# A change to a kernel

A Trainium2 kernel in raw Bass. Each change is traced through the code before it is run; then its result is given, and at the end why.

## The inputs

From the reference program:

~~~python
D_MODEL = 1024
BATCH = 1
SEQ = 256
DEPTH = 2
CHUNK = 64
N_MIXERS = 2
D_FF = 256 * ((8 * D_MODEL // 3 + 255) // 256)
RMS_EPS = 1e-6
L2_EPS = 1e-6
SC_WIDTH = 3
GDN_HEAD_DIM = 128
GDN_K_HEADS = D_MODEL // 128
GDN_V_HEADS = 2 * GDN_K_HEADS
GDN_KEY_DIM = GDN_K_HEADS * GDN_HEAD_DIM
GDN_VAL_DIM = GDN_V_HEADS * GDN_HEAD_DIM
GDN_CONV_WIDTH = 4
GDN_CONV_DIM = 2 * GDN_KEY_DIM + GDN_VAL_DIM
GDN_IN_DIM = GDN_CONV_DIM + GDN_VAL_DIM + 2 * GDN_V_HEADS
N_SC_LAYERS = (DEPTH + 1) // 2
N_GDN_LAYERS = DEPTH // 2
N_NORMS = 6
DEPTH_2 = 1
NSA_HEADS = 8
NSA_KV_HEADS = 2
NSA_HEAD_DIM = 64
NSA_GROUP = NSA_HEADS // NSA_KV_HEADS
NSA_WIDTH = NSA_HEADS * NSA_HEAD_DIM
CMP_BLOCK = 32
CMP_STRIDE = 16
SLC_BLOCK = 64
SLC_TOPK = 16
WINDOW = 512
Q_BLOCK = 128
FORCE_SCORE = 1e4
NEG_INF = -1e30
RWKV_HEADS = 8
RWKV_HEAD_DIM = 64
RWKV_WIDTH = RWKV_HEADS * RWKV_HEAD_DIM
DECAY_RANK = 64
ICLR_RANK = 64
VRES_RANK = 32
GATE_RANK = 128
LNX_EPS = 1e-5 * RWKV_HEAD_DIM
EPS = 1e-6
def setup_inputs(seed=0):
    out = dict(first_inputs(seed))
    for name, value in second_inputs(seed + 1).items():
        if name != "x":
            out[name + "_2"] = value
    return out
def setup_inputs(seed=0):
    import zlib
    import numpy as np
    out = dict(_drawn_inputs(seed))
    spreads = {}
    factors = {'gdn_dt_bias': 53.976,
     'gdn_norm_w': 4.634,
     'qk_gain_2': 8.0,
     'cmp_pe_2': 7.28,
     'rwkv_w_up_2': 4.495,
     'rwkv_k_k_2': 34.162,
     'rwkv_k_a_2': 3.441,
     'rwkv_ln_w_2': 3.864,
     'rwkv_ln_b_2': 23.71,
     'gdn_a_log': 8.0}
    for name, (base, spread) in spreads.items():
        noise = np.random.default_rng([zlib.crc32(name.encode()), seed]).standard_normal(out[name].shape)
        drawn = base * np.exp(spread * noise) if base else spread * noise
        out[name] = __import__('jax').numpy.asarray(drawn.astype(out[name].dtype))
    for name, factor in factors.items():
        out[name] = (out[name] * factor).astype(out[name].dtype)
    return out
~~~

## The kernel

This version passes the check below. Parts that the changes do not touch are left out, as marked.

~~~python
from contextlib import ExitStack
import numpy as np
import concourse.bass as bass
from concourse import mybir
F32 = mybir.dt.float32
F32R = mybir.dt.float32r
ALU = mybir.AluOpType
ACT = mybir.ActivationFunctionType
AX = mybir.AxisListType
P = 128
SEQ = 256
TB = SEQ // P
# ... lines 13 to 20 left out
ROWS = 2
RAWS, HIGHS = 10, 6
AHEAD = HIGHS - 1
GW = 512
def column_rows(ins):
    def rows(ap):
# ... lines 27 to 43 left out
def weight_groups(ins):
    g = []
    def halves(name, w, off, step, n, piece, k):
# ... lines 47 to 155 left out
def build(nc, ins, out, stages):
# ... lines 157 to 160 left out
    def add_tiles(gi, k0, k1):
        rows = groups[gi][4] if groups[gi][3] < GW // 4 and len(groups[gi][2]) == 1 else ROWS
# ... lines 163 to 184 left out
    with ctx:
# ... lines 186 to 206 left out
        ident = sb("ident", [P, P])
# ... lines 208 to 238 left out
        acc0, acc1, tr, aux = ([p[:, i, :] for i in range(2)] for p in pairs)
        acc = [acc0, acc1]
        banks = acc0 + acc1 + aux
# ... lines 242 to 286 left out
        class Carve:
            def __init__(self, start, size):
                self.at, self.end = start, start + size
# ... lines 290 to 300 left out
        place, earlier, count = [], [], [0] * 6
# ... lines 302 to 329 left out
        def at_acc(gi, tb):
            return banks[place[gi][tb]]
# ... lines 332 to 345 left out
        def load(sp, t):
# ... lines 347 to 357 left out
            rows = w.rearrange("(k p) c -> p k c", p=P)[:, k0:k0 + kn, :]
            for h in range(2):
                if len(cols) == 2:
                    sp.dma_start(dst[:, :, h * piece:(h + 1) * piece], rows[:, :, cols[h]:cols[h] + piece]).then_inc(landed[t % RAWS], 16)
                else:
                    ks = slice(h * kn // 2, (h + 1) * kn // 2)
                    sp.dma_start(dst[:, ks, :], rows[:, ks, cols[0]:cols[0] + n]).then_inc(landed[t % RAWS], 16)
# ... lines 365 to 388 left out
        def tile_products(pe, t, tb, xa, xb, before=None):
# ... lines 390 to 411 left out
        def products(pe, gi, xa, xb, before=None, at_=None, then=None, at2=None, then2=None):
# ... lines 413 to 419 left out
        def turned_products(pe, gi, two, then={}, second_pair=None):
            k = groups[gi][4]
            for i, t in enumerate(tiles_of[gi]):
# ... lines 423 to 426 left out
                for c in range(4):
# ... lines 428 to 430 left out
                    for kk in range(kn):
                        cols = slice(kk * GW + c * P, kk * GW + (c + 1) * P)
                        nc.tensor.matmul(o, high[t % HIGHS][:, cols], xhl[:, k0 + kk, :, :].rearrange("p two t -> p (two t)"), start=(k0 + kk == 0), stop=False)
                    for kk in range(kn):
                        cols = slice(kk * GW + c * P, kk * GW + (c + 1) * P)
# ... lines 436 to 454 left out
        def last_products(pe, gi, s, xa, xb, before=None, then={}, skip=0):
# ... lines 456 to 472 left out
        def keep_clock(pe, count, bank=aux[1]):
            for _ in range(count):
                nc.tensor.matmul(bank[:, 0:P], ident[:, :], ones[:, :], start=True, stop=True)
        def turn_x(pe, s, tb, h):
# ... lines 477 to 482 left out
            for i in range(4):
                mm = nc.tensor.transpose(tr[u % 2][:, i * P:(i + 1) * P], res[:, tb, (4 * h + i) * P:(4 * h + i + 1) * P], ident[:, :])
# ... lines 485 to 633 left out
        def transpose_prod(pe, gi, u):
# ... lines 635 to 637 left out
            for c in range(2):
                for tb in range(TB):
                    mm = nc.tensor.transpose(tr[u % 2][:, c * SEQ + tb * P:c * SEQ + (tb + 1) * P],
                                             prod[gi % 2][tb][:, c * P:(c + 1) * P], ident[:, :])
# ... lines 642 to 651 left out
        def hidden_low(dve, g, u, hhc):
            dve.wait_ge(hh_ready, hhc + g + 1)
            fh, fl = (x[:, :, :].rearrange("p c t -> p (c t)") for x in (hh, hl))
            s = slice(g * 512, (g + 1) * 512)
            nc.vector.tensor_tensor(fl[:, s], tr[u % 2][:, :], fh[:, s].bitcast(F32), ALU.subtract).then_inc(tr_free[u % 2], 1)
        FG = FC // 2
        class Ffn:
            factor, half_first = 0.5, False
            def __init__(self, name, g0, vector):
                self.name, self.g0, self.gain = name, g0, vector
                self.up, self.out = first[name + "_up"], first[name + "_down"]
                self.head = self.up
                self.n, self.norm, self.sil, self.hhc = plan["pre"], plan["post"], plan["sil"], plan["hhc"]
                self.norm_unit = plan["unit"]
                self.unit = plan["unit"] + DC // 2
                self.unscaled = plan["ffn"]
                plan["ffn"] += 1
                plan["pre"] += 1
                plan["post"] += 1
                plan["unit"] += DC // 2 + (2 if self.n else 4)
                plan["sil"] += 2
                plan["hhc"] += 1
# ... lines 674 to 679 left out
            def factors_pe(self, pe):
# ... lines 681 to 683 left out
                for tb in range(TB):
                    mm = nc.tensor.transpose(tr[u % 2][:, tb * P:(tb + 1) * P], prs[:, tb:tb + 1].broadcast_to([P, P]), ident[:, :])
# ... lines 686 to 805 left out
        class ShortConv:
            factor, half_first, unscaled = 1.0, True, None
            def __init__(self):
                self.cv, self.b, self.out = first["sc_cv"], first["sc_b"], first["sc_out"]
                self.head = self.cv
                self.n, self.norm = plan["pre"], plan["post"]
                self.norm_unit = plan["unit"]
                self.unit = plan["unit"] + DC // 2
                plan["pre"] += 1
                plan["post"] += 1
                self.sil = plan["sil"]
                plan["sil"] += 8
                plan["unit"] += DC // 2 + 4 + 4
                self.g0 = lambda c: vcol("norm_g", 2 * DC + c)
            def sp(self, sp):
                gain_sp(sp, self.norm, ins["norm_g"][0, 3, :])
            def turn_y(self, pe, v):
# ... lines 823 to 827 left out
                for c in range(2):
                    for tb in range(TB):
                        mm = nc.tensor.transpose(
                            tr[u % 2][:, c * SEQ + tb * P:c * SEQ + (tb + 1) * P],
                            prod[(self.b + g) % 2][tb][:, (2 * h + c) * P:(2 * h + c + 1) * P], ident[:, :])
# ... lines 833 to 928 left out
            def pool(self, pool, nxt):
                for u in range(4):
                    pool.wait_ge(sc_hh, u + 1)
                    nc.gpsimd.tensor_tensor(hl[:, 2 * u:2 * u + 2, :].rearrange("p c t -> p (c t)"), y_fm[u % 2],
                                            hh[:, 2 * u:2 * u + 2, :].rearrange("p c t -> p (c t)").bitcast(F32),
                                            ALU.subtract).then_inc(sc_hl, 1)
                between_pool(pool, self, nxt)
# ... lines 936 to 943 stand in the diff
                self.u_psum = sem(tag + "_u_psum")
                self.t_psum = sem(tag + "_t_psum")
                self.u_ready = sem(tag + "_u_ready")
                self.t_ready = sem(tag + "_t_ready")
            def nth(self, r, l, h, levels):
                return len(self.parts) * (r * levels + l) + h + 1
            def all_done(self, r):
                return 2 * len(self.parts) * self.levels * (r + 1)
            def second(self, m, l):
                return m.rearrange("p j (k two b) -> p j k two b", two=2, b=1 << l)[:, :, :, 1, :]
            def tiles(self, h):
                for i, j in enumerate(self.parts[h]):
                    for f in range(2):
                        yield i, j, f, slice(64 * f, 64 * f + 64), slice(64 * (i % 2), 64 * (i % 2) + 64)
            def pool(self, pool, r):
                U = self.U(r)
                nc.gpsimd.tensor_copy(U[:, :, :], eye[:, :].unsqueeze(1).broadcast_to([P, U.shape[1], 64])).then_inc(self.identity, 1)
            def turned_bank(self, h, i):
                return self.bt[h][i // 8], i % 8 * 64
            def start_pe(self, pe, r, h):
                A = self.A(r)
                for i, j, f, rows, _ in self.tiles(h):
                    bank, o = self.turned_bank(h, i)
                    mm = nc.tensor.matmul(bank[rows, o:o + 64], A[rows, j, rows], ident[rows, rows], start=True, stop=True)
# ... lines 968 to 973 stand in the diff
                return mm
            def x_pe(self, pe, r, l, h):
                A, U = self.A(r), self.U(r)
                pe.wait_ge(self.u_ready, 2 * self.nth(r, l - 1, h, self.levels))
                self.turn_pe(U, h).then_inc(self.t_psum, 1)
                for i, j, f, rows, turned in self.tiles(h):
                    mm = nc.tensor.matmul(self.bx[h][f][turned, i // 2 * 32:(i // 2 + 1) * 32], A[rows, j, rows], self.second(U[:, :, :], l)[rows, j], start=True, stop=True)
                mm.then_inc(self.x_psum, 1)
            def u_pe(self, pe, r, l, h):
                pe.wait_ge(self.x_ready, 2 * self.nth(r, l, h, self.levels))
                pe.wait_ge(self.t_ready, self.nth(r, l - 1, h, self.levels - 1))
                for i, j, f, rows, turned in self.tiles(h):
                    mm = nc.tensor.matmul(self.bx[h][i % 2][rows, 256 + i // 2 * 32:256 + (i // 2 + 1) * 32], self.T[turned, j // 2, f, :],
                                          self.X[turned, f, j // 2, :], start=True, stop=True)
                mm.then_inc(self.u_psum, 1)
# ... lines 989 to 995 stand in the diff
            def x_dve(self, dve, r, l, h):
                p = self.parts[h]
                n = len(p) // 2
                mask = lvmask[:, l, :].unsqueeze(1).broadcast_to([P, n, 32])
                dve.wait_ge(self.x_psum, self.nth(r, l, h, self.levels))
                for f in range(2):
                    nc.vector.tensor_tensor(self.X[:, f, p[0] // 2:p[0] // 2 + n, :], self.bx[h][f][:, 0:n * 32].rearrange("p (j c) -> p j c", j=n), mask,
                                            ALU.mult).then_inc(self.x_ready, 1)
            def u_dve(self, dve, r, l, h):
                p, b = self.parts[h], 1 << l
                n = len(p) // 2
                dve.wait_ge(self.u_psum, self.nth(r, l - 1, h, self.levels - 1))
                for q in range(2):
                    u = self.second(self.U(r)[:, p[0] + q:p[-1] + 1:2, :], l)
                    d = self.bx[h][q][:, 256:256 + n * 32].rearrange("p (j k b) -> p j k b", j=n, b=b)
                    nc.vector.tensor_tensor(u, u, d, ALU.subtract).then_inc(self.u_ready, 1)
            def start_dve(self, dve, r, h):
                p = self.parts[h]
                n = len(p) // 2
                dve.wait_ge(self.x_psum, self.nth(r, 0, h, self.levels))
                for q in range(2):
                    for i in range(0, len(p), 8):
                        m = min(8, len(p) - i) // 2
                        x = nc.vector.tensor_tensor(self.X[:, q, p[i] // 2:p[i] // 2 + m, :],
                                                    self.bt[h][i // 8][:, 0:m * 128].rearrange("p (j q c) -> p j q c", q=2, c=64)[:, :, q, 1:64:2],
# ... lines 1021 to 1023 left out
                dve.wait_ge(self.x_ready, 2 * self.nth(r, 0, h, self.levels))
                for q in range(2):
                    u = self.U(r)[:, p[0] + q:p[-1] + 1:2, 1:64:2]
                    nc.vector.tensor_tensor(u, u, self.X[:, q, p[0] // 2:p[0] // 2 + n, :], ALU.subtract).then_inc(self.u_ready, 1)
        class GatedDelta:
# ... lines 1029 to 1041 left out
            def __init__(self):
# ... lines 1043 to 1075 left out
                self.A = [c(f"gdn_A{i}", [8, P]) for i in range(2)]
                self.T, self.X, self.X6 = c("gdn_T", [4, 2, 64]), c("gdn_X", [2, 4, 32]), c("gdn_X6", [4, 64])
# ... lines 1078 to 1089 left out
                self.U = c("gdn_U", [8, P])
# ... lines 1091 to 1145 left out
                self.g_o_psum = sem("gdn_o_psum")
                self.g_o_half = sem("gdn_o_half")
                self.g_o_ready = sem("gdn_o_ready")
                self.g_osq_ready = sem("gdn_osq_ready")
                self.g_ored = sem("gdn_ored")
                self.g_oms = sem("gdn_oms")
                self.g_orn_ready = sem("gdn_orn_ready")
                self.g_o_normed = sem("gdn_o_normed")
                self.g_o_gated = sem("gdn_o_gated")
                self.g_zhh = sem("gdn_zhh")
                self.inv = Inverse("gdn_inv", (range(8),), 6, lambda r: self.A[r % 2], lambda r: self.Uc[r % 2], self.T, self.X,
                                   ((aux[0],),), ((aux[1], banks[3]),))
                self.g_last_t = sem("gdn_last_t")
                self.g_last_x = sem("gdn_last_x")
                self.g_last_u = sem("gdn_last_u")
                self.g_last_t_ready = sem("gdn_last_t_ready")
                self.g_last_x_ready = sem("gdn_last_x_ready")
                self.g_U_corner = sem("gdn_U_corner")
                self.g_U_diag = sem("gdn_U_diag")
            def sp(self, sp):
                gain_sp(sp, self.norm, ins["norm_g"][1, 3, :])
            def small_sp(self, sp):
                if self.norm:
# ... lines 1169 to 1188 left out
            def turn_gates_pe(self, pe):
# ... lines 1190 to 1193 left out
                for tb in range(TB):
                    mm = nc.tensor.transpose(aux[1][:, 64 + tb * n:64 + (tb + 1) * n], self.sq[0][0:n, tb * P:(tb + 1) * P],
                                             ident[0:n, 0:n])
# ... lines 1197 to 1241 left out
            def pairs_pe(self, pe, s):
                if s < 8:
# ... lines 1244 to 1248 left out
                    for c in range(2):
                        for tb in range(TB):
                            mm = nc.tensor.transpose(tr[u % 2][:, c * SEQ + tb * P:c * SEQ + (tb + 1) * P],
                                                     prod[s // 2 % 2][tb][:, (2 * (s % 2) + c) * P:(2 * (s % 2) + c + 1) * P], ident[:, :])
                    mm.then_inc(tr_ready, 1)
                if s >= 2:
# ... lines 1255 to 1262 left out
                    for tb in range(TB):
                        for c in range(2):
                            mm = nc.tensor.transpose(self.back_bank(p)[:, tb * 256 + c * P:tb * 256 + (c + 1) * P],
                                                     self.channels(p)[:, c, tb * P:(tb + 1) * P], ident[:, :])
# ... lines 1267 to 1277 left out
            def back_act(self, act, p):
                bank = self.back_bank(p)
# ... lines 1280 to 1282 left out
                nc.scalar.activation(self.sq[p % 2][:, :], bank[:, :], ACT.Square).then_inc(self.g_sq_ready, 1)
                if p >= 4:
                    nc.scalar.activation(self.kt[:, :, 2 * (p - 4):2 * (p - 4) + 2, :], bank[:, :].rearrange("p (t c d) -> p t c d", t=TB, c=2),
# ... lines 1286 to 1301 left out
            def norms_dve(self, dve, p):
                dst, B = (self.s_qs, p) if p < 4 else (self.s_ks, p - 4)
                heads, vheads = slice(2 * B, 2 * B + 2), slice(4 * B, 4 * B + 4)
                dve.wait_ge(self.g_sq_ready, p + 1)
                nc.vector.tensor_reduce(dst[:, :, heads], self.sq[p % 2][:, :].rearrange("p (t c d) -> p t c d", t=TB, c=2), AX.X,
# ... lines 1307 to 1330 left out
            def value_in_pe(self, pe, s):
# ... lines 1332 to 1340 left out
                for c in range(2):
                    for tb in range(TB):
                        mm = nc.tensor.transpose(banks[2][:, c * SEQ + tb * P:c * SEQ + (tb + 1) * P],
                                                 prod[s // 2 % 2][tb][:, (2 * (s % 2) + c) * P:(2 * (s % 2) + c + 1) * P], ident[:, :])
                mm.then_inc(self.g_v_psum, 1)
            def value_in_act(self, act, s):
# ... lines 1347 to 1349 left out
                for c in range(2):
                    nc.scalar.activation(self.cv[s % 2][:, c * SEQ:(c + 1) * SEQ], banks[2][:, c * SEQ:(c + 1) * SEQ],
                                         ACT.Copy, scale=vcol("gdn_conv", 3 * 32 + 2 * s + c)).then_inc(self.g_tap3, 1)
            def value_taps_dve(self, dve, s):
                dve.wait_ge(self.g_tap3, 2 * s + 2)
                for k in range(1, 4):
                    for c in range(2):
# ... lines 1357 to 1359 left out
                        x = nc.vector.scalar_tensor_tensor(o, banks[2][:, c * SEQ:(c + 1) * SEQ - k],
# ... lines 1361 to 1365 left out
            def value_back_pe(self, pe, s):
                pe.wait_ge(self.g_silu, s + 1)
                for tb in range(TB):
                    for c in range(2):
                        mm = nc.tensor.transpose(banks[2][:, tb * 256 + c * P:tb * 256 + (c + 1) * P],
                                                 self.cv[s % 2][:, c * SEQ + tb * P:c * SEQ + (tb + 1) * P], ident[:, :])
                mm.then_inc(self.g_t2, 1)
            def value_back_dve(self, dve, s):
# ... lines 1374 to 1377 left out
                nc.vector.tensor_tensor(self.vb[:, :, h:h + 2, :], banks[2][:, :].rearrange("p (t c d) -> p t c d", t=TB, c=2), rn,
# ... lines 1379 to 1543 left out
            def pool(self, pool, nxt):
                self.spread_pool(pool, 0)
                self.inv.pool(pool, 0)
                self.mask_pool(pool, 0)
                self.key_root_pool(pool)
                for R in range(self.NB + 1):
                    if R + 1 < self.NB:
# ... lines 1551 to 1554 left out
                        self.inv.pool(pool, R + 1)
# ... lines 1556 to 1610 left out
            def inverse_pe(self, pe, B, i):
                if i == 0:
# ... lines 1613 to 1617 left out
                    self.inv.start_pe(pe, B, 0)
                elif i < 11:
                    (self.inv.x_pe if i % 2 else self.inv.u_pe)(pe, B, (i + 1) // 2, 0)
# ... lines 1621 to 1624 left out
            def inverse_act(self, act, B, i):
                if i < 11 and i % 2:
                    self.inv.t_act(act, B, (i + 1) // 2, 0)
# ... lines 1628 to 1630 left out
            def inverse_dve(self, dve, B, i):
                if i == 0:
                    self.inv.start_dve(dve, B, 0)
                elif i < 11:
                    (self.inv.x_dve if i % 2 else self.inv.u_dve)(dve, B, (i + 1) // 2, 0)
# ... lines 1636 to 1766 left out
            def decay_act(self, act, B):
                act.wait_ge(self.g_D_psum, 2 * B + 1)
                for a in range(2):
                    nc.scalar.activation(self.A[B % 2][:, 4 * a:4 * a + 4, :].rearrange("p j s -> p (j s)"), tr[a][:, :], ACT.Exp).then_inc(self.g_D_ready, 1)
            def decay_turned_pe(self, pe, B):
                pe.wait_ge(self.g_D_ready, 2 * B + 2)
                for a in range(2):
                    for j in range(4):
                        mm = nc.tensor.transpose(tr[a][:, j * P:(j + 1) * P], self.A[B % 2][:, 4 * a + j, :], ident[:, :])
# ... lines 1776 to 1785 left out
            def grams_pe(self, pe, B):
                pe.wait_ge(self.g_DT_ready, 2 * B + 2)
                pe.wait_ge(self.g_silu, 5 + B)
                for a in range(2):
                    for tb in range(TB):
                        kf = self.kf[:, 2 * B + a, tb * P:(tb + 1) * P]
                        qf = self.qf[:, 2 * B + a, tb * P:(tb + 1) * P]
                        c = slice((2 * a + tb) * P, (2 * a + tb + 1) * P)
# ... lines 1794 to 1796 left out
            def grams_dve(self, dve, B):
# ... lines 1798 to 1800 left out
                for j in range(8):
                    a, v, tb = j // 4, j // 2 % 2, j % 2
                    A = self.A[B % 2][:, j, :]
                    nc.vector.scalar_tensor_tensor(
                        A, tr[0][:, (2 * a + tb) * P:(2 * a + tb + 1) * P], self.s_br2[:, tb, 4 * B + 2 * a + v:4 * B + 2 * a + v + 1],
                        A, ALU.mult, ALU.mult).then_inc(self.g_A_ready, 1)
# ... lines 1807 to 1813 left out
            def last_x_pe(self, pe, B):
                lo, hi = slice(0, 64), slice(64, 128)
                A, Uc = self.A[B % 2], self.Uc[B % 2]
                pe.wait_ge(self.inv.u_ready, self.inv.all_done(B))
                self.inv.turn_pe(Uc, 0).then_inc(self.g_last_t, 1)
                for j in range(8):
                    turned = slice(64 * (j % 2), 64 * (j % 2) + 64)
                    mm = nc.tensor.matmul(aux[1][turned, j // 2 * 64:(j // 2 + 1) * 64], A[hi, j, lo], Uc[hi, j, :], start=True, stop=True)
                mm.then_inc(self.g_last_x, 1)
            def last_u_pe(self, pe, B):
                pe.wait_ge(self.g_last_t_ready, B + 1)
                pe.wait_ge(self.g_last_x_ready, B + 1)
                for j in range(8):
                    turned = slice(64 * (j % 2), 64 * (j % 2) + 64)
                    mm = nc.tensor.matmul((aux[1], banks[3])[j % 2][0:64, 256 + j // 2 * 64:256 + (j // 2 + 1) * 64], self.T[turned, j // 2, 0, :],
                                          self.X6[turned, j // 2, :], start=True, stop=True)
                mm.then_inc(self.g_last_u, 1)
            def last_act(self, act, B):
                act.wait_ge(self.g_last_t, B + 1)
                nc.scalar.activation(self.T[:, :].rearrange("p j f c -> p (j f c)"), aux[0][:, :], ACT.Copy).then_inc(self.g_last_t_ready, 1)
            def last_x_dve(self, dve, B):
                dve.wait_ge(self.g_last_x, B + 1)
                nc.vector.tensor_copy(self.X6[:, :, :].rearrange("p j c -> p (j c)"), aux[1][:, 0:256]).then_inc(self.g_last_x_ready, 1)
            def last_u_dve(self, dve, B):
                dve.wait_ge(self.g_last_u, B + 1)
                dve.wait_ge(self.g_U_diag, 2 * B + 2)
                for q in range(2):
                    nc.vector.tensor_scalar(self.U[0:64, q:8:2, 64:128], (aux[1], banks[3])[q][0:64, 256:512].rearrange("p (j c) -> p j c", c=64),
                                            -1.0, None, ALU.mult).then_inc(self.g_U_corner, 1)
            def last_diag_act(self, act, B):
                if B:
                    act.wait_ge(self.g_v1_psum, B)
                act.wait_ge(self.inv.u_ready, self.inv.all_done(B))
                for f in range(2):
                    nc.scalar.activation(self.U[:, :, 64 * f:64 * f + 64], self.Uc[B % 2][:, :, :], ACT.Copy,
                                         scale=lohi[:, f:f + 1]).then_inc(self.g_U_diag, 1)
            def values0_pe(self, pe, B):
# ... lines 1851 to 1859 left out
                for v in range(4):
                    mm = nc.tensor.matmul(tr[0][:, v * P:(v + 1) * P], self.U[:, 2 * v, :], self.vb[:, 0, 4 * B + v, :], start=True, stop=True)
# ... lines 1862 to 1904 left out
            def values1_pe(self, pe, B):
                pe.wait_ge(self.g_r_ready, 4 * B + 4)
                for v in range(4):
                    mm = nc.tensor.matmul(tr[0][:, v * P:(v + 1) * P], self.U[:, 2 * v + 1, :], self.vt[:, v, :], start=True, stop=True)
# ... lines 1909 to 1935 left out
            def mean_dve(self, dve, B):
                heads = slice(4 * B, 4 * B + 4)
                for tb in range(TB):
                    dve.wait_ge(self.g_osq_ready, 2 * B + tb + 1)
                    dve.wait_ge(self.g_qe_ready, 1)
                    nc.vector.tensor_reduce(self.oss[:, tb, heads], self.vn[:, tb], AX.X, ALU.add).then_inc(self.g_ored, 1)
# ... lines 1942 to 1944 left out
            def root_pool(self, pool, B):
                heads = slice(4 * B, 4 * B + 4)
# ... lines 1947 to 1961 left out
            def turn_pe(self, pe, B, h):
# ... lines 1963 to 1966 left out
                for c in range(2):
                    for tb in range(TB):
                        mm = nc.tensor.transpose(tr[u % 2][:, c * SEQ + tb * P:c * SEQ + (tb + 1) * P],
                                                 self.vb[:, tb, 4 * B + 2 * h + c, :], ident[:, :])
# ... lines 1971 to 1983 left out
        class Steps:
            def __init__(self, name, order):
                self.sem, self.order, self.n = sem(name), order, 0
                self.at = {x: i + 1 for i, x in enumerate(order)}
# ... lines 1988 to 1993 left out
        class Mixer:
# ... lines 1995 to 1997 left out
            def __init__(self):
# ... lines 1999 to 2037 left out
                self.bt, self.kt, self.vt = (c(f"rw_{x}t", [TB, 512]) for x in "bkv")
# ... lines 2039 to 2059 left out
                self.nm, self.sm, self.inv_, self.coef = (c("mix_" + x, [2, 4]) for x in ("nm", "sum", "inv", "coef"))
# ... lines 2061 to 2066 left out
                self.A = slab_("rw_A", [16, P], 0)
# ... lines 2068 to 2070 left out
                self.X = at("rw_X", [P, 2, 8, 32], arena_at + 12 * K)
                self.U = at("rw_U", [P, 16, ND], gate_at)
                self.T = slab_("rw_T", [8, 2, ND], 40)
# ... lines 2074 to 2076 left out
                self.RM = at("rw_RM", [P, NH, ND], gain_at)
                self.M = at("rw_M", [P, 4, ND], gain_at + 2 * K)
                self.y = slab_("rw_y", [TB, NH, ND], 0)
                self.ysq = slab_("rw_ysq", [TB, NH, ND], 36)
                self.yf = slab_("rw_yf", [4, SEQ], 28)
                self.onh = slab_("mix_onh", [4, SEQ], 20, F32R)
                self.onl = slab_("mix_onl", [4, SEQ], 24, F32R)
                self.orh = slab_("mix_orh", [4, SEQ], 4, F32R)
# ... lines 2085 to 2091 stand in the diff
                if self.post:
                    sp.wait_ge(res_ready, 4 * (self.post - 1))
                for c in range(2):
                    for a in range(2):
                        sp.dma_start(self.w1[64 * a:64 * a + 64, c], ins["cmp_w1_2"][0, c].rearrange("(l two) d e -> two d l e", two=2)[a]).then_inc(self.w1_in, 16)
            def small_sp(self, sp):
                if self.post:
                    sp.wait_ge(res_ready, 4 * self.post)
# ... lines 2100 to 2107 left out
            def turn(self, pe, u, src):
                free_unit(pe, u)
                for c in range(2):
                    for tb in range(TB):
                        mm = nc.tensor.transpose(tr[u % 2][:, c * SEQ + tb * P:c * SEQ + (tb + 1) * P], src(c, tb), ident[:, :])
# ... lines 2113 to 2117 left out
            def turn_z(self, pe):
                self.bank_done(pe, self.kv)
                for c in range(2):
                    u = self.uc + c
                    free_unit(pe, u)
                    for g in range(2):
                        for tb in range(TB):
                            src = prod[self.kv % 2][tb][:, c * P + 64 * g:c * P + 64 * g + 64]
                            o = g * SEQ + tb * P
                            nc.tensor.matmul(tr[u % 2][0:64, o:o + P], src, ident[:, :], start=True, stop=True)
                            if tb == 0:
                                mm = nc.tensor.matmul(tr[u % 2][64:128, o:o + P - 1], src, ident[:, 1:P], start=True, stop=True)
                            else:
                                mm = nc.tensor.matmul(tr[u % 2][64:128, o - 1:o + P - 1], src, ident[:, :], start=True, stop=True)
# ... lines 2132 to 2316 left out
            def heads_norm(self, dve, name, sq, at_, n, f, eps):
                nc.vector.tensor_reduce(self.nst[:, :, at_:at_ + n], sq.rearrange("p t (h d) -> p t h d", d=ND),
                                                    AX.X, ALU.add).then_inc(self.DV.sem, self.DV.one(name + "red"))
# ... lines 2320 to 2322 left out
            def dve(self, dve, nxt):
# ... lines 2324 to 2336 left out
                for a in range(2):
                    r = slice(64 * a, 64 * a + 64)
# ... lines 2339 to 2393 left out
                def y_low(u):
                    v = self.uy + u
                    dve.wait_ge(AC.sem, AC.at["y_high", u])
                    s_ = slice(2 * u, 2 * u + 2)
# ... lines 2398 to 2449 left out
            def nsa_pe(self, pe):
# ... lines 2451 to 2478 left out
                for tb in range(TB):
                    for c in range(4):
                        o = (tb * 4 + c) * 16
                        for g in range(2):
                            r = slice(64 * g, 64 * g + 64)
# ... lines 2484 to 2487 left out
                for u in range(8):
# ... lines 2489 to 2499 left out
                    for g in range(2):
                        s_, bank = self.S[u % 2][g], (tr[0], aux[1])[g]
                        if u < 2:
                            nc.tensor.transpose(bank[:, 3 * P:4 * P], self.cs[:, u, 4 * g:4 * g + 4, :].rearrange("p h n -> p (h n)"), ident[:, :])
                        for k in range(3):
                            mm = nc.tensor.transpose(bank[:, k * P:(k + 1) * P], s_[:, k * P:(k + 1) * P], ident[:, :])
# ... lines 2506 to 2509 left out
            def values_pe(self, pe, c):
# ... lines 2511 to 2517 left out
                for tb in range(TB):
                    o = (c % 2) * SEQ + tb * P
                    n = 2 * tb + 3
                    for i in range(n):
                        for g in range(2):
                            r = slice(64 * g, 64 * g + 64)
# ... lines 2524 to 2530 left out
            def scores_pe(self, pe, u):
# ... lines 2532 to 2537 left out
                for tb in range(TB):
                    for g in range(2):
                        r = slice(64 * g, 64 * g + 64)
# ... lines 2541 to 2552 left out
            def nsa_act(self, act):
# ... lines 2554 to 2577 left out
                for u in range(8):
# ... lines 2579 to 2590 left out
                    for g in range(2):
                        bank = (tr[0], aux[1])[g]
                        if u < 2:
                            nc.scalar.activation(self.PTc[u][:, g * P:(g + 1) * P], bank[:, 3 * P:4 * P], ACT.Copy).then_inc(AC.sem, AC.one(("PTc", u, g)))
                        nc.scalar.activation(self.PT[u % 2][g][:, :], bank[:, 0:384], ACT.Copy).then_inc(AC.sem, AC.one(("PT", u) if g else ("PTb", u)))
# ... lines 2596 to 2603 left out
            def masked(self, dve, u):
# ... lines 2605 to 2611 left out
                for b in range(2):
                    s_ = self.S[u % 2][b]
                    dve.wait_ge(DV.sem, DV.at["sm", u, b])
                    for tb in range(TB):
                        i = 2 * b + tb
                        nc.vector.tensor_reduce(self.nm[:, u % 2, i:i + 1], s_[:, 0:P] if tb == 0 else s_[:, P:3 * P], AX.X, ALU.max,
                                                       negate=True).then_inc(DV.sem, DV.one(("nm", u, b, tb)))
            def nsa_dve(self, dve):
# ... lines 2620 to 2638 left out
                nc.vector.tensor_reduce(self.cm[:, :, :], cs, AX.X, ALU.max).then_inc(DV.sem, DV.one("cmax"))
# ... lines 2640 to 2643 left out
                nc.vector.tensor_reduce(self.csum[:, :, :], cs, AX.X, ALU.add).then_inc(DV.sem, DV.one("csum"))
# ... lines 2645 to 2668 left out
            def weights_dve(self, dve, u):
# ... lines 2670 to 2672 left out
                nc.vector.reciprocal(self.inv_[:, u % 2, :], self.sm[:, u % 2, :]).then_inc(DV.sem, DV.one(("inv", u)))
                dve.wait_ge(DV.sem, DV.at["inv", u])
# ... lines 2675 to 2690 left out
            def side_turn(self, pe, i, h):
                gi, ch = self.rw[i]
                self.bank_done(pe, gi)
                for c in range(2):
                    for tb in range(TB):
                        mm = nc.tensor.transpose(tr[1][:, c * SEQ + tb * P:c * SEQ + (tb + 1) * P],
                                                 prod[gi % 2][tb][:, (2 * h + c) * P:(2 * h + c + 1) * P], ident[:, :])
                mm.then_inc(self.PE.sem, self.PE.one(("turned", ch + 2 * h)))
            def side_pe(self, pe):
# ... lines 2700 to 2704 left out
                for i in range(2):
                    r = slice(64 * i, 64 * i + 64)
# ... lines 2707 to 2740 left out
                for h in range(2):
# ... lines 2742 to 2746 left out
                    for p in (2 * h, 2 * h + 1):
                        for tb in range(TB):
                            mm = nc.tensor.matmul(tr[1][:, (p % 2) * SEQ + tb * P:(p % 2) * SEQ + (tb + 1) * P],
                                                  self.tmp[2][:, :, :].rearrange("p a t -> p (a t)")[:, (tb * 4 + p) * P:(tb * 4 + p + 1) * P],
                                                  ident[:, :], start=True, stop=True)
# ... lines 2752 to 2886 left out
            def rwkv_pe(self, pe):
# ... lines 2888 to 2917 left out
                self.gram_pe(self.al, self.be, acc[1], 0).then_inc(PE.sem, PE.one(("A", 0)))
                pe.wait_ge(AC.sem, AC.at["tm", 0, 1])
                pe.wait_ge(AC.sem, AC.at["tm", 2, 1])
                self.gram_pe(self.al, self.be, tr, 1).then_inc(PE.sem, PE.one(("A", 1)))
                yield
                for i in range(11):
                    if i == 0:
                        pe.wait_ge(AC.sem, AC.at["A", 0, 1])
                        pe.wait_ge(DV.sem, DV.at["A", 1, 1])
# ... lines 2927 to 2932 left out
                    elif i == 2:
                        pe.wait_ge(DV.sem, DV.at["G1", 1, 1])
                        for c in range(4):
                            tb, hf = c // 2, c % 2
                            rows = slice(64 * hf, 64 * hf + 64)
# ... lines 2938 to 2958 left out
                pe.wait_ge(self.inv.u_ready, self.inv.all_done(0))
                pe.wait_ge(DV.sem, DV.at["RB", 1, 1])
                for c in range(4):
                    tb, hf = c // 2, c % 2
                    rows = slice(64 * hf, 64 * hf + 64)
                    tt = slice(64 * c, 64 * c + 64)
# ... lines 2965 to 3008 left out
            def rwkv_act(self, act):
# ... lines 3010 to 3020 left out
                act.wait_ge(PE.sem, PE.at["A", 0])
                for hp in range(2):
                    nc.scalar.activation(self.part(self.A, 0, hp), acc[1][hp][:, :].rearrange("p (q t s) -> p q t s", q=2, t=2),
                                         ACT.Copy).then_inc(AC.sem, AC.one(("A", 0, hp)))
# ... lines 3025 to 3041 left out
                for c in range(4):
                    hf = c % 2
                    rows = slice(64 * hf, 64 * hf + 64)
# ... lines 3045 to 3094 left out
            def rwkv_dve(self, dve):
# ... lines 3096 to 3106 left out
                dve.wait_ge(PE.sem, PE.at["A", 1])
                for hp in range(2):
                    nc.vector.tensor_copy(self.part(self.A, 1, hp), tr[hp][:, :].rearrange("p (q t s) -> p q t s", q=2, t=2)).then_inc(DV.sem, DV.one(("A", 1, hp)))
# ... lines 3110 to 3125 left out
                for c in range(4):
                    tb, hf = c // 2, c % 2
                    rows = slice(64 * hf, 64 * hf + 64)
                    if c:
                        dve.wait_ge(PE.sem, PE.at["aM", c])
                        for hp in range(2):
                            nc.vector.tensor_tensor(self.N1[rows, hp:8:2, :], tr[hp][rows, 0:4 * ND].rearrange("p (q d) -> p q d", q=4),
                                                    self.gv[rows, tb, hp:8:2, :], ALU.add).then_inc(DV.sem, DV.one(("N1", c) if hp else ("N1", c, 0)))
# ... lines 3134 to 3143 left out
                    nc.vector.tensor_scalar(self.SA[rows].rearrange("p h d -> p (h d)"), acc[1][0][rows, :], -1.0, None, ALU.mult).then_inc(DV.sem, DV.one(("SA", c)))
# ... lines 3145 to 3192 left out
            def mean_dve(self, dve, tb):
                DV, mean = self.DV, self.ln[:, tb, 0:8]
                dve.wait_ge(DV.sem, DV.at["yb", tb])
                nc.vector.tensor_reduce(mean, self.y[:, tb], AX.X, ALU.add).then_inc(DV.sem, DV.one(("ysum", tb)))
# ... lines 3197 to 3202 left out
            def var_dve(self, dve, tb):
                DV, var = self.DV, self.ln[:, tb, 8:16]
                dve.wait_ge(self.AC.sem, self.AC.at["ysq", tb])
                nc.vector.tensor_reduce(var, self.ysq[:, tb], AX.X, ALU.add).then_inc(DV.sem, DV.one(("ysqs", tb)))
# ... lines 3207 to 3234 left out
        class ConvFfn:
            norm, half_first = None, False
            def __init__(self):
                self.up, self.out = first["ffn2_up"], first["ffn2_down"]
                self.head = self.up
                self.n, self.post = plan["pre"], plan["post"]
                self.norm_unit = plan["unit"]
                self.unit = plan["unit"] + DC // 2
                plan["pre"] += 1
                plan["post"] += 1
                plan["unit"] += DC // 2 + 2 * FG
                self.g0 = lambda c: vcol("norm_ffn", c)
                self.tap2, self.tap1, self.half, self.silu_done, self.y_done, self.high_done, self.low_done = (
                    sem("ffn2_" + x) for x in ("tap2", "tap1", "half", "silu", "y", "high", "low"))
                c = Carve(arena_at, 10 * 4096)
                self.conv = [[c(f"ffn2_conv{i}{h}", [2, SEQ]) for h in range(2)] for i in range(2)]
                self.y = [c(f"ffn2_y{i}", [2 * SEQ]) for i in range(2)]
# ... lines 3252 to 3373 left out
        def rows_start(eng, b, sem_):
            r = 0
            for _, rows, n in vec_rows[b]:
                for c in range(P // rows.shape[1]):
                    eng.dma_start(stage_rows[b][r:r + n, c * rows.shape[1]:(c + 1) * rows.shape[1]], rows).then_inc(sem_, 16)
# ... lines 3379 to 3431 left out
        def _(pool):
            pool.memset(ident[:, :], 0.0).then_inc(ident_zero, 1)
# ... lines 3434 to 3444 left out
            pool.tensor_tensor(eye[:, :], ident[:, 0:64], ident[:, 64:128], ALU.add).then_inc(consts, 1)
# ... lines 3446 to 3530 left out
~~~

## The check

Each version is built for the chip and then run in the instruction-level simulator with its race detector on. The run must end, and the outputs must be finite and agree with the reference within bounds. A version can fail by a data race, a semaphore race, a deadlock, NaN or inf, wrong values, a read of memory that it has not written, or a refusal by the build. The simulator fills memory that was never written with NaN and refuses most reads of bytes that still belong to an earlier tile.

## Change 1, to the kernel above

~~~diff
--- before.py
+++ after.py
@@ -936,8 +936,8 @@
         def g1(i, n):
             return lambda c: vcol("norm_g", (6 * i + n) * DC + c)
         class Inverse:
-            def __init__(self, tag, parts, levels, A, U, T, X, bt, bx):
-                self.parts, self.levels, self.A, self.U, self.T, self.X, self.bt, self.bx = parts, levels, A, U, T, X, bt, bx
+            def __init__(self, tag, parts, levels, A, U, T, X, bt, bx, halves=False):
+                self.parts, self.levels, self.A, self.U, self.T, self.X, self.bt, self.bx, self.halves = parts, levels, A, U, T, X, bt, bx, halves
                 self.identity = sem(tag + "_identity")
                 self.x_psum = sem(tag + "_x_psum")
                 self.x_ready = sem(tag + "_x_ready")
@@ -968,6 +968,13 @@
                 mm.then_inc(self.x_psum, 1)
             def turn_pe(self, U, h):
                 p = self.parts[h]
+                if self.halves:
+                    for i in range(0, len(p), 2):
+                        for f in range(2):
+                            rows = slice(64 * f, 64 * f + 64)
+                            mm = nc.tensor.transpose(self.bt[h][f][:, 32 * i:32 * i + 64], U[rows, p[i]:p[i] + 2, :].rearrange("p j c -> p (j c)"),
+                                                     ident[rows, rows])
+                    return mm
                 for i in range(0, len(p), 2):
                     bank, o = self.turned_bank(h, i)
                     mm = nc.tensor.transpose(bank[:, o:o + 128], U[:, p[i]:p[i] + 2, :].rearrange("p j c -> p (j c)"), ident[:, :])
@@ -989,7 +996,10 @@
             def t_act(self, act, r, l, h):
                 p = self.parts[h]
                 act.wait_ge(self.t_psum, self.nth(r, l - 1, h, self.levels - 1))
-                for i in range(0, len(p), 8):
+                for f in range(2 if self.halves else 0):
+                    n = len(p) // 2
+                    x = nc.scalar.activation(self.T[:, p[0] // 2:p[0] // 2 + n, f, :], self.bt[h][f][:, 0:64 * n].rearrange("p (j c) -> p j c", c=64), ACT.Copy)
+                for i in range(0, 0 if self.halves else len(p), 8):
                     n = min(8, len(p) - i)
                     x = nc.scalar.activation(self.T[:, p[i] // 2:(p[i] + n) // 2].rearrange("p j f c -> p (j f c)"), self.bt[h][i // 8][:, 0:n * 64], ACT.Copy)
                 x.then_inc(self.t_ready, 1)
@@ -2085,7 +2095,7 @@
                 self.orl = slab_("mix_orl", [4, SEQ], 32, F32R)
                 self.yh = slab_("mix_yh", [8, SEQ], 8, F32R)
                 self.yl = slab_("mix_yl", [8, SEQ], 16, F32R)
-                self.inv = Inverse("rw_inv", (range(16),), 6, lambda r: self.A, lambda r: self.U, self.T, self.X, (aux,), (tr,))
+                self.inv = Inverse("rw_inv", (range(16),), 6, lambda r: self.A, lambda r: self.U, self.T, self.X, (aux,), (tr,), halves=True)
             def sp(self, sp):
                 pass
             def w1_sp(self, sp):
~~~

### Trace

**Step 1. The hunks.**
- Hunk 1: `Inverse.__init__` gains `halves=False`. The `gdn_inv` call passes no such argument and keeps the old paths.
- Hunk 2: `turn_pe` gains a branch of half-height transposes, `U[rows, p[i]:p[i] + 2, :]` into `self.bt[h][f][:, 32 * i:32 * i + 64]` with `ident[rows, rows]`. It touches the banks in `bt`; the caller attaches `t_psum`.
- Hunk 3: `t_act` gains one copy per `f` from `bt[h][f]` into `T[:, .., f, :]`; the old loop runs zero times when `halves` is set. Semaphores `t_psum`, `t_ready`.
- Hunk 4: `rw_inv` gets `halves=True`, with `parts = (range(16),)`, `bt = (aux,)`, `bx = (tr,)`, `U` of shape `[P, 16, ND]`, `T` of shape `[8, 2, ND]` per partition. The old `t_act` copies `n * 64 = 512` columns into `(j f c)` with j = 4, f = 2, so `ND` = 64.

**Step 2. Does T receive the same values as before?**
Old path, pair i: the input `U[:, i:i+2, :]` is [128, 128] with free index (j, c). The output has partition (j, c) and column r, the partition of U. It lands in `aux[i // 8]` at `i % 8 * 64`. The copy puts it in `T[(j,c), i // 2, f, c']` with r = 64f + c'.

New path: the input `U[rows, i:i+2, :]` is [64, 128], the output is [128, 64], with partition (j, c) and column c' = r − 64f.
- i = 0: columns 0:64 of `aux[0]` (f = 0) and of `aux[1]` (f = 1).
- i = 2: columns 64:128.
- i = 8: columns 256:320.
- i = 14: columns 448:512, the end of the 512-value bank.

`t_act` has n = 8 and reads `aux[f][:, 0:512]` as (j = 8, c = 64) into `T[:, 0:8, f, :]`. Pair i sits at column 32i = 64·(i/2), so it is slot j = i // 2. `u_pe` reads `self.T[turned, j // 2, f, :]` and finds the same element as before. All 512 columns and 128 partitions of both banks are written before the copy, so no unwritten byte is read.

**Step 3. Are the operands legal?**
The data starts at partition 64f and `ident[rows, rows]` starts at the same partition, a 64×64 diagonal block of the identity. The output starts at PSUM partition 0. The Trainium skill, "TensorE: Matmul & The Clock Gate", states that the row position follows the start partition of the two inputs and the column position follows that of the output, each at 0, 32, 64 or 96. Tiles (0, 0) and (64, 0) meet this. The shapes agree with `out = in.T @ identity`: [128, 64] × [64, 64] gives [128, 64]. A transpose with fewer than 128 rows is already built in `turn_gates_pe` (`ident[0:n, 0:n]`), at partition 0; for a start at 64 the stated rule is what allows it. The ScalarE copy reads fp32 from PSUM and writes SBUF with dim 0 as partitions and a step of 128 elements between slots of 64: legal.

**Step 4. Do two row tiles meet in one bank inside `turn_pe`?**
The Trainium skill, "PSUM — Partial Sum Buffer", states that different row tiles may not access the same bank at the same time, and that two such TensorE writes of one tiling mode into one bank × quadrant raise a collision. In the new loop f = 0 (rows 0–63) always writes `aux[0]` and f = 1 (rows 64–127) always writes `aux[1]`. The index `self.bt[h][f]` closes this. Transposes packed into one bank at disjoint columns accumulate nothing, so clearing of written-bits does no harm.

**Step 5. The neighbours that follow on TensorE.**
In `x_pe` the last transpose (i = 14, f = 1, `aux[1]`) is followed with no semaphore by matmuls into `self.bx[h][f]`, that is `tr[f]`, from rows 64f. Those are other banks than `aux`, and there too row tile f keeps to bank `tr[f]`. No shared bank arises.

**Step 6. The neighbours that precede on TensorE.**
`start_pe` writes `bank[rows, o:o + 64]` in `aux[i // 8]`, from both row tiles. Question: can a start matmul from rows 64–127 into `aux[1][64:128]` overlap a new transpose, or one from rows 64–127 into `aux[0]` overlap a rows 0–63 transpose into `aux[0]`? `x_pe` at l = 1 first runs `pe.wait_ge(self.u_ready, 2 * self.nth(r, 0, h, 6))` = 2·1 = 2. `start_dve` gives those two increments after `dve.wait_ge(self.x_psum, 1)`, set on the last start matmul, and after `dve.wait_ge(self.x_ready, 2)`, which follows its reads of `aux`. Lines 1021 to 1023 with the `x_ready` increments are left out. The chain x_psum → u_ready puts all start matmuls before the first transpose.

For l = 2 to 5 the inversion's previous TensorE work is `u_pe`, into `tr`, and `u_ready` at 4, 6, 8, 10 follows `u_psum`. Other mixer work interleaved through `yield` and using `aux[1]` is in left-out lines; both `aux` banks were fully occupied over the same span before the change.

**Step 7. Semaphore counts.**
`turn_pe` returns the last transpose, and `t_psum` gets one increment per level, values 1 to 5. The TensorE page cited in step 3 states that matmuls start and end in program order, so one increment on the last covers all 16. `t_act` waits for `nth(0, l − 1, 0, 5)` = l: 1 at l = 1, 3 at l = 3, 5 at l = 5. Then two copies run, and `x.then_inc(self.t_ready, 1)` sits on the f = 1 copy. The old loop also issued two copies (i = 0 and i = 8) with one increment on the second. `x` is bound in both modes: by the new loop for `rw_inv`, by the old loop for `gdn_inv`, where `range(0)` is empty. `u_pe` waits on `t_ready` ≥ l, which matches one increment per level.

**Step 8. Is the first copy covered by the increment on the second?**
The f = 0 copy carries no increment. `u_pe` reads `T[.., 0, :]` after `t_ready`. The PSUM page lists the ScalarE queue as strict FIFO, and the increment fires on completion of the later instruction of that queue. The two copies write disjoint bytes of T (f = 0 and f = 1 interleaved in runs of 64), and neither reads what the other writes, so no same-engine hazard lies between them.

**Step 9. Reuse of `aux` and T at the next level.**
Transposes of level l + 1 overwrite both banks. They come after `u_pe` of level l in the TensorE stream, which has passed `pe.wait_ge(self.t_ready, l)`; both copies out of `aux` are then over. The copies of level l + 1 overwrite T after `t_psum` ≥ l + 1, which follows `u_ready` and so `u_psum` of level l, set on the last matmul that reads T. VectorE meanwhile touches `tr` and `acc[1]`, so ScalarE on `aux` meets no other engine in its bank.

**Step 10. Other callers and space.**
`last_x_pe` calls `turn_pe` on `gdn_inv`, which keeps the old layout that `last_act` expects. No other call of the `rw_inv` turn is printed. No buffer and no semaphore is added.

**Step 11. Weighing.**
No fault was found: layout, coverage and counts agree with the old path. The riskiest new access is the pair of row-tiled transposes running together, closed by `self.bt[h][f]`, which gives each row tile its own bank. A residual risk is a builder refusal of a transpose at row 64, which the stated tile rule permits. The forecast is that the version passes.

Verdict before the run: it passes the check (chance of passing: 88 in 100).

### Result

The version passed the check. It also gave the right result on a Trainium2 chip.

## Why change 1 passed

A near version failed with a data race:

~~~text
PsumBankConflict: PSUM bank conflict (core 0): Activation READ(acc1) and the earlier PE WRITE(acc1) both use PSUM bank 3, partitions 0-31, and nothing orders them: the earlier instruction is PE instruction #3827 and engine Activation is only synchronized with PE instructions through #3817.
Prior Instruction I-12616 :  PE Matmult out=[dt.float32@acc1_set+576:[[1024, 64], [1, 32]]] in=[dt.float32@gdn_Uc0_95_set+33026:[[512, 64], [4, 16], [1, 2]], dt.float32@gdn_A0_90_set+66112:[[1024, 64], [1, 64]]] start_tensor_calc=True stop_tensor_calc=True tile_size=(64, 64) tile_position=(64, 0) 
[cut]
~~~

From that version to this one (the hunks that bear on the fault; one other is left out):

~~~diff
--- before.py
+++ after.py
@@ -937,6 +937,6 @@
             return lambda c: vcol("norm_g", (6 * i + n) * DC + c)
         class Inverse:
-            def __init__(self, tag, parts, levels, A, U, T, X, bt, bx, tt):
-                self.parts, self.levels, self.A, self.U, self.T, self.X, self.bt, self.bx, self.tt = parts, levels, A, U, T, X, bt, bx, tt
+            def __init__(self, tag, parts, levels, A, U, T, X, bt, bx, halves=False):
+                self.parts, self.levels, self.A, self.U, self.T, self.X, self.bt, self.bx, self.halves = parts, levels, A, U, T, X, bt, bx, halves
                 self.identity = sem(tag + "_identity")
                 self.x_psum = sem(tag + "_x_psum")
@@ -969,10 +969,14 @@
             def turn_pe(self, U, h):
                 p = self.parts[h]
+                if self.halves:
+                    for i in range(0, len(p), 2):
+                        for f in range(2):
+                            rows = slice(64 * f, 64 * f + 64)
+                            mm = nc.tensor.transpose(self.bt[h][f][:, 32 * i:32 * i + 64], U[rows, p[i]:p[i] + 2, :].rearrange("p j c -> p (j c)"),
+                                                     ident[rows, rows])
+                    return mm
                 for i in range(0, len(p), 2):
-                    for f in range(2):
-                        rows = slice(64 * f, 64 * f + 64)
-                        bank, o = self.tt[h][f]
-                        mm = nc.tensor.transpose(bank[:, o + 32 * i:o + 32 * i + 64], U[rows, p[i]:p[i] + 2, :].rearrange("p j c -> p (j c)"),
-                                                 ident[rows, rows])
+                    bank, o = self.turned_bank(h, i)
+                    mm = nc.tensor.transpose(bank[:, o:o + 128], U[:, p[i]:p[i] + 2, :].rearrange("p j c -> p (j c)"), ident[:, :])
                 return mm
             def x_pe(self, pe, r, l, h):
@@ -991,13 +995,13 @@
                 mm.then_inc(self.u_psum, 1)
             def t_act(self, act, r, l, h):
+                p = self.parts[h]
                 act.wait_ge(self.t_psum, self.nth(r, l - 1, h, self.levels - 1))
-                self.turned_act(act, h).then_inc(self.t_ready, 1)
-            def turned_act(self, act, h):
-                p = self.parts[h]
-                n = len(p) // 2
-                for f in range(2):
-                    bank, o = self.tt[h][f]
-                    x = nc.scalar.activation(self.T[:, p[0] // 2:p[0] // 2 + n, f, :], bank[:, o:o + 64 * n].rearrange("p (j c) -> p j c", c=64), ACT.Copy)
-                return x
+                for f in range(2 if self.halves else 0):
+                    n = len(p) // 2
+                    x = nc.scalar.activation(self.T[:, p[0] // 2:p[0] // 2 + n, f, :], self.bt[h][f][:, 0:64 * n].rearrange("p (j c) -> p j c", c=64), ACT.Copy)
+                for i in range(0, 0 if self.halves else len(p), 8):
+                    n = min(8, len(p) - i)
+                    x = nc.scalar.activation(self.T[:, p[i] // 2:(p[i] + n) // 2].rearrange("p j f c -> p (j f c)"), self.bt[h][i // 8][:, 0:n * 64], ACT.Copy)
+                x.then_inc(self.t_ready, 1)
             def x_dve(self, dve, r, l, h):
                 p = self.parts[h]
@@ -1161,5 +1165,5 @@
                 self.g_zhh = sem("gdn_zhh")
                 self.inv = Inverse("gdn_inv", (range(8),), 6, lambda r: self.A[r % 2], lambda r: self.Uc[r % 2], self.T, self.X,
-                                   ((aux[0],),), ((aux[1], banks[3]),), (((aux[0], 0), (banks[3], 256)),))
+                                   ((aux[0],),), ((aux[1], banks[3]),))
                 self.g_last_t = sem("gdn_last_t")
                 self.g_last_x = sem("gdn_last_x")
@@ -2092,5 +2096,5 @@
                 self.yh = slab_("mix_yh", [8, SEQ], 8, F32R)
                 self.yl = slab_("mix_yl", [8, SEQ], 16, F32R)
-                self.inv = Inverse("rw_inv", (range(16),), 6, lambda r: self.A, lambda r: self.U, self.T, self.X, (aux,), (tr,), (((aux[0], 0), (aux[1], 0)),))
+                self.inv = Inverse("rw_inv", (range(16),), 6, lambda r: self.A, lambda r: self.U, self.T, self.X, (aux,), (tr,), halves=True)
             def sp(self, sp):
                 pass
~~~

The weakest place is `t_act`: it waits on `t_psum` only, set on the last transpose, while `x_pe` goes straight on to matmuls into `self.bx[h][f]`. Nothing orders the ScalarE copies against those matmuls. The Trainium skill, "PSUM — Partial Sum Buffer", gives the rule: two engines on one bank × quadrant collide, even at disjoint columns. The banks must therefore differ. For `rw_inv` the line `(aux,), (tr,), halves=True` secures it: copies read `aux[f]`, matmuls write `tr[f]`. `gdn_inv` keeps `halves=False`; its copy reads `aux[0]` while the same matmuls write `aux[1]` and `banks[3]`.

The near version used half-height transposes for `gdn_inv` too, with `(banks[3], 256)` for f = 1, which is also `bx[0][1]`. The message names the writer. `acc1_set+576` is 512 + 64: `acc1[1]` = `banks[3]`, column `i // 2 * 32` = 64, partitions 0–63, so i = 4; `tile_position=(64, 0)` gives f = 1. That matmul is number 2·4 + 1 + 1 = 10 after the last transpose, and #3827 − #3817 = 10, so #3817 is likely the transpose that increments `t_psum`. The reader is cut from the message; it is likely the f = 1 copy of columns 256:512. Writer columns 64:96 do not overlap these; message and page agree that the shared bank and quadrant suffice. The near version on a chip: not run.

The trace in hindsight. Step 5 decided it: the matmuls after the transposes go to `tr[f]`, not `aux`; with steps 1 and 10 (`gdn_inv` keeps the old path) this closes the near version's fault. Step 5 tested TensorE against TensorE only, and step 9 ordered the ScalarE copies against the next level's transposes and named VectorE beside them, so the pair of an `x_pe` matmul write and a ScalarE read at the same level was never put as a question; step 11 ranked the row tiles as riskiest instead. Steps 6 and 9 rested on left-out lines for interleaved mixer work and the `x_ready` increments; step 8 inferred completion order from FIFO order. The result settles step 11's doubt: the transpose at row 64 builds and gave the right result on the chip.

To carry over. When a change chooses the PSUM bank that a ScalarE copy reads, list the matmuls issued after the instruction that signals the copy and before TensorE next waits for that copy, and check that none writes that bank and quadrant. Disjoint columns do not separate them.
